# A change to a kernel

A Trainium2 kernel in raw Bass. Each change is traced through the code before it is run; then its result is given, and at the end why.

## The inputs

From the reference program:

~~~python
D_MODEL = 1024
BATCH = 1
SEQ = 256
DEPTH = 1
GRID_W = 64
CTX_LEN = 256
N_HEADS = 4
D_KEY = D_MODEL // 2
D_VAL = D_MODEL
HEAD_K = D_KEY // N_HEADS
HEAD_V = D_VAL // N_HEADS
DECAY_RANK = 16
DECAY_TAU = 16.0
CHUNK = 64
D_CONV = D_MODEL
CONV_W = 3
D_FF = ((-(-8 * D_MODEL // 3)) + 255) // 256 * 256
EPS = 1e-6
IN_SPLITS = (D_KEY, D_KEY, D_VAL, D_VAL, 2 * DECAY_RANK, D_CONV, D_CONV, D_CONV, D_MODEL, D_MODEL)
N_IN = sum(IN_SPLITS)
Q_BLOCK = 128
D_FF_2 = 2816
FFN_RES_WEIGHT = 0.5
ADA_SUBLAYERS = 3
ADA_WIDTH = ADA_SUBLAYERS * 3 * D_MODEL
MLA_HEADS = 8
MLA_Q_RANK = 256
MLA_KV_RANK = 128
MLA_NOPE = 64
MLA_ROPE = 32
MLA_V = 64
ROPE_THETA = 10000.0
CA_HEADS = 8
CA_HEAD_DIM = 64
CA_LEFT_CHUNKS = 8
CA_BAND = CA_LEFT_CHUNKS + 1
MAX_REL_DIST = 256
CA_WIDTH = CA_HEADS * CA_HEAD_DIM
MLA_OUT_WIDTH = MLA_HEADS * MLA_V
W_IN_COLS = MLA_Q_RANK + MLA_KV_RANK + MLA_ROPE + 3 * CA_WIDTH + 2 * D_MODEL
NEG_INF = -1e30
_drawn_inputs = setup_inputs
def setup_inputs(seed=0):
    out = dict(first_inputs(seed))
    for name, value in second_inputs(seed + 1).items():
        if name != "x":
            out[name + "_2"] = value
    return out
def setup_inputs(seed=0):
    import zlib
    import numpy as np
    out = dict(_drawn_inputs(seed))
    spreads = {}
    factors = {'ctx': 2.909,
     'c_ctx': 4.092,
     'b_ada': 4.261,
     'g_mix': 6.292,
     'w_dec_up': 3.168,
     'b_dec': 38.377,
     'g_head': 64.0,
     'g_ffn': 29.118,
     'g_final': 2.794,
     'mla_q_norm_2': 8.0,
     'mla_kv_norm_2': 3.252,
     'rel_bias_2': 4.617,
     'ffn2_norm_2': 3.999}
    for name, (base, spread) in spreads.items():
        noise = np.random.default_rng([zlib.crc32(name.encode()), seed]).standard_normal(out[name].shape)
        drawn = base * np.exp(spread * noise) if base else spread * noise
        out[name] = __import__('jax').numpy.asarray(drawn.astype(out[name].dtype))
    for name, factor in factors.items():
        out[name] = (out[name] * factor).astype(out[name].dtype)
    return out
~~~

## The kernel

This version passes the check below. Parts that the changes do not touch are left out, as marked.

~~~python
import math
from contextlib import ExitStack
import concourse.bass as bass
from concourse import mybir
F32 = mybir.dt.float32
F32R = mybir.dt.float32r
U32 = mybir.dt.uint32
I32 = mybir.dt.int32
ALU = mybir.AluOpType
ACT = mybir.ActivationFunctionType
AX = mybir.AxisListType
P = 128
D = 1024
T = 256
TT = T // P
KD = D // P
EPS = 1e-6
H1, HK, HV = 4, 128, 256
RANK = 16
# ... lines 20 to 29 left out
UC = 256
RING = 3
# ... lines 32 to 34 left out
P1 = ([("dd", 0)] + [("k", n) for n in range(2)] + [("v", n) for n in range(4)] + [("q", n) for n in range(2)]
# ... lines 36 to 45 left out
DUAL = ("dd", "k", "v")
U_K, U_V, U_Q, U_CB = (P1.index((s, 0)) for s in ("k", "v", "q", "cb"))
TOKEN_MAJOR = ("v", "g", "mix_out", "ql", "kl", "cv", "out2")
def unit_banks(base, plan):
# ... lines 50 to 56 stand in the diff
            b = [0, 1, 2, 3]
        elif kind in ("bra", "brb"):
# ... lines 59 to 66 left out
BANKS1, BEFORE1 = unit_banks(0, P1)
# ... lines 68 to 71 left out
    for kind, _ in plan:
        if kind in DVE_EVACS:
# ... lines 74 to 86 left out
ADA = []
# ... lines 88 to 102 left out
GATE_UNITS = [0, 12, 24, 36, 48]
NORM_UNITS = {2: (4, 8), 3: (16, 20), 4: (28, 32), 5: (40, 44)}
VEC = {"g_mix": 0, "g_ffn": 8, "ffn1_norm_2": 16, "mix_norm_2": 24, "ffn2_norm_2": 32,
       "b_dec": 40, "w_conv": 48, "mla_q_norm_2": 72, "mla_kv_norm_2": 74}
NVEC = 75
PARTIAL = {2: 0, 5: 2}
BROWS = 48 + 72
ADA2_STEP = [1, 3, 5, 7]
def build(nc, a, out):
    with ExitStack() as ctx:
        def sb(name, shape, dt=F32):
            return ctx.enter_context(nc.sbuf_tensor(name, shape, dt))
        def sem(name):
            return ctx.enter_context(nc.semaphore(name))
        X = sb("X", [P, TT, D])
        raw = [sb(f"raw{i}", [P, KD * UC]) for i in range(RING)]
        whi = [sb(f"whi{i}", [P, KD * UC], F32R) for i in range(RING)]
        wlo = [sb(f"wlo{i}", [P, KD * UC], F32R) for i in range(RING)]
        ada_raw = sb("ada_raw", [P, KD, UC])
        A_both = sb("A_both", [P, KD, 2, T], F32R)
        A_hi, A_lo = A_both[:, :, 0, :], A_both[:, :, 1, :]
        B_hi = sb("B_hi", [P, KD, T], F32R)
        B_lo = sb("B_lo", [P, KD, T], F32R)
# ... lines 126 to 129 left out
        bank = [twin[i // 2][:, i % 2, :] for i in range(8)]
        def at(kb, words):
            return arena[:, int(kb * KB):int(kb * KB) + words]
        def at3(kb, *shape):
            n = math.prod(shape)
            v = at(kb, n)
            if len(shape) == 2:
                return v.rearrange("p (a b) -> p a b", a=shape[0])
            if len(shape) == 3:
                return v.rearrange("p (a b c) -> p a b c", a=shape[0], b=shape[1])
            return v
        ident = at(85, P)
# ... lines 142 to 149 left out
        vec = cols(80)
        bcol = cols(BROWS)
        c3 = cols(KD, 3)
        shift = cols(2, KD)
        scale = cols(2, KD)
# ... lines 155 to 165 left out
        acc = at(0, 20 * UC)
        GR = at(20, D)
        ada0 = [at3(8 * j, KD, UC) for j in range(8)]
        ctxX = at3(64, TT, D)
# ... lines 170 to 176 stand in the diff
        v_c = at3(32, TT, D)
        sigb = at3(32, KD, T)
        qT1 = at3(40, H1, T)
        kT1 = at3(44, H1, T)
# ... lines 181 to 196 left out
        T0, T1 = at(81, 512), at(83, 512)
        yT = X[:, :, :].rearrange("p t d -> p (t d)").rearrange("p (k t) -> p k t", k=KD)
        Xf = X[:, :, :].rearrange("p t d -> p (t d)")
        cbS = [Xf[:, 0:512], at(77, 512)]
# ... lines 201 to 209 stand in the diff
        aF, bF = at(60, 512), at(62, 512)
        xg = at3(44, TT, D)
        qf = at3(24, TT, H2, QH)
        kf = at3(30, TT, H2, QH)
# ... lines 214 to 223 left out
        U = at(72, 2048)
# ... lines 225 to 242 left out
        landed = [sem(f"landed{i}") for i in range(RING)]
        hi_ready = sem("hi_ready")
        lo_ready = sem("lo_ready")
        unit_used = sem("unit_used")
        act_evac = sem("act_evac")
# ... lines 248 to 258 left out
        vec_in = sem("vec_in")
        x_in = [sem("x_in0"), sem("x_in1")]
        dec_in = sem("dec_in")
        xr_in = sem("xr_in")
        u_in = sem("u_in")
# ... lines 264 to 271 stand in the diff
        as_mm = sem("as_mm")
        as_done = sem("as_done")
# ... lines 274 to 278 left out
        xn_done = sem("xn_done")
        tr_done = sem("tr_done")
        h_done = sem("h_done")
        h_dve = sem("h_dve")
        hhi_done = sem("hhi_done")
        hlo_done = sem("hlo_done")
# ... lines 285 to 394 left out
        def cview(w, c0, n=UC):
            return w.rearrange("(k p) n -> p k n", p=P)[:, :, c0:c0 + n]
        def unit_source(kind, n):
            w1, w2 = a["w_in"][0], a["w_in_2"][0]
            first = {"dd": (w1, DD0), "k": (w1, K0), "v": (w1, V0), "q": (w1, Q0), "g": (w1, G0), "cb": (w1, CB0),
                     "cc": (w1, CC0), "ch": (w1, CHH0), "ga": (w1, GA0), "gb": (w1, GB0),
                     "conv_out": (a["w_conv_out"][0], 0), "gla_out": (a["w_gla_out"][0], 0),
                     "mix_out": (a["w_mix_out"][0], 0), "ql": (w2, QL0), "kl": (w2, KL0), "cq": (w2, CQ0),
                     "ck": (w2, CK0), "cv": (w2, CV0), "ga2": (w2, SA0), "gb2": (w2, SB0),
# ... lines 404 to 410 stand in the diff
                return cview(a["mla_w_ukv_2"][0], 0, 1024), 1, 1024
            w = a["w_branch_a_2"][0] if kind == "bra" else a["w_branch_b_2"][0]
            return cview(w, 512 * n, 512), 4, 512
        ffn_w = [(a["w_ffn_in"][0], a["w_ffn_out"][0]), (a["ffn1_w_in_2"][0], a["ffn1_w_out_2"][0]),
                 (a["ffn2_w_in_2"][0], a["ffn2_w_out_2"][0])]
        def ada_source(n):
            blk, c0 = ADA[n]
            w = a["w_ada"][0] if blk == 0 else a["w_ada_2"][0]
            return w.rearrange("(p k) n -> p k n", k=KD)[:, :, c0:c0 + UC]
        tok = "o (t p) d -> p (o t) d"
        block = ctx.enter_context(nc.Block())
        @block.sync
        def _(sp):
            def load_unit(u, kind, n):
                src, k, w = unit_source(kind, n)
                if u >= RING:
                    sp.wait_ge(lo_ready, u - RING + 1)
                dst = raw[ring(u)][:, 0:k * w].rearrange("p (k w) -> p k w", k=k)
                sp.dma_start(dst, src).then_inc(landed[ring(u)], 16)
# ... lines 430 to 432 left out
            def load_ffn(f):
# ... lines 434 to 445 left out
                def step(i, m):
# ... lines 447 to 449 left out
                    if f < 2:
                        n0 = NADA1 + NADAF * f
                        blk, c0 = ADA[n0 + m]
                        w = (a["w_ada"] if blk == 0 else a["w_ada_2"])[0].rearrange("(p k) n -> p k n", k=KD)
                        if n0 == NADA1 and m == 0:
                            sp.wait_ge(*ada_done(n0 - 1))
                        else:
                            sp.wait_ge(ada_mac, lin(KD, i, KD * ada_order(n0)))
                        sp.dma_start(ada_raw[:], w[:, :, piece(UC, i, c0 - UC * m, UC)]).then_inc(ada_landed, 16)
# ... lines 459 to 461 left out
                load(u0 + 1, 0, w_in[:, :, DFF:DFF + UC], KD)
                step(0, 0)
                feed_forward_steps(sp, f, step)
                load(u0 + 3 * NF - 1, 0, w_out[:, 2 * (NF - 1):2 * NF, :], 2)
# ... lines 466 to 488 stand in the diff
            load_ffn(0)
            sp.wait_ge(x_ready, 2)
            for q, name in enumerate(("g_final", "final_norm_2")):
                if q == 0:
                    sp.dma_start(finrow[q], a[name].partition_broadcast(P)).then_inc(fin_in, 16)
            rb = a["rel_bias_2"]
            sp.dma_start(U, bass.AP(tensor=rb.tensor, offset=129 * H2, ap=[[H2, P], [1, T * H2]])).then_inc(u_in, 16)
# ... lines 496 to 501 left out
            sp.wait_ge(x_ready, 6)
            sp.dma_start(finrow[1], a["final_norm_2"].partition_broadcast(P)).then_inc(fin_in, 16)
            yv = out.rearrange(tok, p=P)
            for t in range(TT):
                sp.wait_ge(out_done, t + 1)
                sp.dma_start(yv[:, t, 0:512], XN[:, t, 0:512]).then_inc(stored, 16)
                sp.wait_ge(out_act, t + 1)
                sp.dma_start(yv[:, t, 512:D], XN[:, t, 512:D]).then_inc(stored, 16)
            sp.wait_ge(stored, 64)
        def hidden_part(v, m):
# ... lines 512 to 521 stand in the diff
            return {0: 6, 3: 2}.get(r, 4)
        def h_count(n, k):
            return 4 + 4 * (n - 2) + 2 * (k // 4) + k % 2 + 1
        def norm_count(n, k):
# ... lines 526 to 533 stand in the diff
            return 3 if j % 2 and j < NJ - 2 else 6
# ... lines 535 to 550 left out
        def _(pool):
            n_chain = [0]
            def link(ins):
                n_chain[0] += 1
                ins.then_inc(pool_chain, 1)
                pool.wait_ge(pool_chain, n_chain[0])
# ... lines 557 to 565 left out
            def norm(n):
                for t in range(TT):
                    c = 2 * n + t
                    pool.wait_ge(sq_done, c + 1)
                    root(rstd[:, c:c + 1], ss[:, c:c + 1], D).then_inc(rstd_done, 1)
# ... lines 571 to 605 left out
            def load_ada(n):
# ... lines 607 to 613 stand in the diff
                dst = acc[:, UC * ada_pos(n):UC * ada_pos(n) + UC]
                pool.wait_ge(*ada_landing(n))
                v = ada_raw
                link(nc.gpsimd.tensor_tensor(v[:], v[:], c3[:, :, s:s + 1].to_broadcast([P, KD, UC]), ALU.mult))
                link(nc.gpsimd.tensor_tensor(v[:, 0:4, :], v[:, 0:4, :], v[:, 4:8, :], ALU.add))
                link(nc.gpsimd.tensor_tensor(v[:, 0:2, :], v[:, 0:2, :], v[:, 2:4, :], ALU.add))
                nc.gpsimd.tensor_tensor(dst, v[:, 0, :], v[:, 1, :], ALU.add).then_inc(ada_sum, 1)
            nc.gpsimd.memset(mhalf, -0.5)
# ... lines 622 to 629 stand in the diff
            nc.gpsimd.memset(causal[0], 1.0)
# ... lines 631 to 640 left out
            nc.gpsimd.memset(msk64.rearrange("p (c j) -> p c j", j=CH)[:, :, 0:1], 0.0).then_inc(consts, 1)
# ... lines 642 to 647 stand in the diff
                adapt(n)
# ... lines 649 to 681 left out
        def _(act):
            n_chain = [0]
            def link(ins):
                n_chain[0] += 1
                ins.then_inc(act_chain, 1)
                act.wait_ge(act_chain, n_chain[0])
            def run(o, i, f=ACT.Copy, **kw):
                return nc.scalar.activation(o, i, f, **kw)
            def split(u, i=0):
                if isinstance(i, int) and u + 3 * i >= UNITS:
                    return
                act.wait_ge(landed[ring(u)], landings(u, i))
                if not isinstance(i, int) or u + 3 * i >= RING:
                    act.wait_ge(unit_used, lin(3, i, u - RING + 1))
                run(whi[ring(u)][:], raw[ring(u)][:]).then_inc(hi_ready, 1)
# ... lines 697 to 713 left out
            def piece_squares(f):
                for t in range(TT):
                    for x in range(2):
# ... lines 717 to 720 left out
                        if f == 0:
                            act.wait_ge(xg_piece, j + 1)
# ... lines 723 to 755 stand in the diff
                        affine(k, h).then_inc(h_done, 1)
                        act.wait_ge(h_done, h_count(n, k))
# ... lines 758 to 763 stand in the diff
            def evac1(u):
                kind, n = P1[u]
                eng, count = EV1[u]
                b = BANKS1[u]
                act.wait_ge(unit_used, u + 1)
# ... lines 769 to 776 stand in the diff
                elif kind == "v":
                    run(v_l[:, :, UC * n:UC * n + UC], b3[0])
                    run(v_c[:, :, UC * n:UC * n + UC], b3[1]).then_inc(act_evac, 1)
                elif kind == "q":
                    run(qT1[:, two, :], b3[0], scale=float(HK) ** -0.5).then_inc(act_evac, 1)
                elif kind in ("cb", "cc"):
                    if n >= 2:
                        act.wait_ge(v_done, n - 1)
                    run((cbS if kind == "cb" else ccS)[n % 2], bank[b[0]][:]).then_inc(act_evac, 1)
                elif kind == "conv_out":
                    run(yT[:, two, :], b3[0]).then_inc(act_evac, 1)
# ... lines 788 to 848 left out
            def gla_front(u):
# ... lines 850 to 858 left out
                    soft_part(2)
# ... lines 860 to 869 stand in the diff
                if slot in (2, 3, 4):
# ... lines 871 to 894 left out
                def high(i, m):
                    act.wait_ge(prod_done, lin(1, i, n0 + 1))
                    run(hidden_part(B_hi, m), hF).then_inc(fhi_done, 1)
# ... lines 898 to 910 left out
            def second():
# ... lines 912 to 955 left out
                for n2 in range(N2):
# ... lines 957 to 972 left out
                    for half in range(2):
# ... lines 974 to 979 left out
                        if slot is not None and slot < NJ:
                            j = slot
                            kind, t, heads = JOBS[j]
                            K = P * (t + 1)
# ... lines 984 to 1007 left out
            def merge_high(kk, m):
# ... lines 1009 to 1012 left out
                run(B_hi[:, k:k + 2, :], b[:].rearrange("p (m t) -> p m t", m=2)).then_inc(ohi_done, 1)
            act.wait_ge(c_in, 48)
            run(c3.rearrange("p k s -> p s k"), craw, ACT.Silu).then_inc(c_silu, 1)
            act.wait_ge(vec_tr, 1)
# ... lines 1017 to 1037 stand in the diff
                    conv_tap(P1[u - 1][1])
                if P1[u - 2][0] == "ch":
                    conv_high(P1[u - 2][1])
# ... lines 1041 to 1063 left out
        def _(pe):
            def mm(o, l, r, start, stop, **kw):
                return nc.tensor.matmul(o, l, r, start=start, stop=stop, **kw)
            def three(o, w, x, stat_w, first, last, **kw):
                (wh, wl), (xh, xl) = w, x
                for j, (p, q) in enumerate(((wh, xh), (wh, xl), (wl, xh))):
                    l, r = (p, q) if stat_w else (q, p)
                    ins = mm(o, l, r, first and j == 0, last and j == 2, **kw)
                return ins
            def step_product(u, o, x, half, token_major, k, start, w0=None, check=True):
                s = ring(u)
                wh = whi[s][:].rearrange("p (k w) -> p k w", k=KD)
                wl = wlo[s][:].rearrange("p (k w) -> p k w", k=KD)
                ms = slice(P * half, P * half + P)
                if token_major:
                    w, xx = (wh[:, k, :], wl[:, k, :]), (x[0][:, k, ms], x[1][:, k, ms])
                else:
                    ws = ms if w0 is None else slice(w0, w0 + P)
                    w, xx = (wh[:, k, ws], wl[:, k, ws]), (x[0][:, k, :], x[1][:, k, :])
                return three(o, w, xx, not token_major, start, k == KD - 1, skip_group_check=not check)
            def product(u, o, x, half, token_major, w0=None):
                for k in range(KD):
# ... lines 1086 to 1094 stand in the diff
                                               k == 0 and half == 0, w0, False)
                return ins
            A, B = (A_hi, A_lo), (B_hi, B_lo)
            def keep_warm(b, count):
                for _ in range(count):
# ... lines 1100 to 1117 stand in the diff
                            ins = nc.tensor.transpose(bank[norm_bank(n, b)][:, c:c + P], src[:, t, P * k:P * k + P],
# ... lines 1119 to 1126 stand in the diff
                pe.wait_ge(gr_in, 16 * (r + 1))
                for x in range(2):
                    c = UC * ada_pos(g0) + 512 * x
                    ins = mm(bank[gate_bank(r) + x][:], ones[:], acc[:, c:c + 512], True, True)
                ins.then_inc(gr_mm, 1)
            def shift_and_scale(n, b):
                pe.wait_ge(*ada_done(NORM_UNITS[n][1] + 3))
                for x in range(2):
                    for k in range(KD):
                        c = UC * ada_pos(NORM_UNITS[n][x]) + P * k
                        ins = mm(bank[b][:, KD * x + k:KD * x + k + 1], acc[:, c:c + P], one, True, True)
                ins.then_inc(as_mm, 1)
# ... lines 1139 to 1213 left out
            def between_chunks(g):
# ... lines 1215 to 1217 left out
                for t in range(TT):
                    for h in range(2):
                        for c in (2 * t, 2 * t + 1):
                            S = state(g, order.index(c))
                            off = CH * (c % 2)
                            ins = mm(bank[2 * t + p][off:off + CH, HV * h:HV * h + HV],
                                     q3[:, h, CH * c:CH * c + CH], S[:, HV * h:HV * h + HV], False, True,
                                     skip_group_check=True)
                ins.then_inc(ox_mm, 1)
            def gla(u, half):
                if (u, half) == (U_K, 0):
                    decay_products(0)
                    decay_products(1)
# ... lines 1231 to 1241 stand in the diff
                slot = 2 * (u - U_Q) + half
                if slot in (0, 1):
                    pe.wait_ge(act_evac, EV1[U_Q - 1][1])
                    ctx_state(2 * slot)
                    ctx_state(2 * slot + 1)
                if slot in (2, 3, 4):
                    chunk_state(0, slot - 2)
                    chunk_state(1, slot - 2)
                if slot == 5:
                    scores(0)
                    scores(1)
                if slot == 6:
                    inside_chunks(0)
                    inside_chunks(1)
                if slot in (7, 8):
                    between_chunks(slot - 7)
                if slot in (9, 10, 11):
                    chunk_state(2, slot - 9)
                    chunk_state(3, slot - 9)
                if slot == 12:
                    scores(2)
                    scores(3)
                if slot == 13:
                    inside_chunks(2)
                    inside_chunks(3)
                if slot in (14, 15):
                    between_chunks(slot - 12)
# ... lines 1269 to 1327 left out
            def second():
                def job(slot):
                    if slot < NJ:
                        kind, t, heads = JOBS[slot]
                        K = P * (t + 1)
# ... lines 1333 to 1433 left out
            def after_half(n2, half, job, out_group):
# ... lines 1435 to 1446 left out
                if g is not None:
# ... lines 1448 to 1456 left out
                    src = qf if g < 4 else kf
# ... lines 1458 to 1464 left out
                if slot is not None:
                    if slot == 0:
                        pe.wait_ge(qk_sb, 8)
                        pe.wait_ge(act_evac, EV2[P2.index(("ukv", 0))][1])
# ... lines 1469 to 1508 stand in the diff
                    continue
                for half in range(2):
# ... lines 1511 to 1515 left out
                    if half:
                        ins.then_inc(unit_used, 1)
# ... lines 1518 to 1539 left out
        def _(dve):
            n_chain = [0]
            def link(ins):
                n_chain[0] += 1
                ins.then_inc(dve_chain, 1)
                dve.wait_ge(dve_chain, n_chain[0])
            def tt(o, x, y, op):
                return nc.vector.tensor_tensor(o, x, y, op)
            def ts(o, x, s1, s2, op0, op1=ALU.bypass):
                if s2 is None:
                    return nc.vector.tensor_scalar(o, x, s1, None, op0)
                return nc.vector.tensor_scalar(o, x, s1, s2, op0, op1)
            def stt(o, x, sc, y, op0, op1):
                return nc.vector.scalar_tensor_tensor(out=o, in0=x, scalar=sc, in1=y, op0=op0, op1=op1)
            def rest(o, x, hi):
                return tt(o, x, hi.bitcast(F32), ALU.subtract)
            def split(u, i=0):
                if isinstance(i, int) and u + 3 * i >= UNITS:
                    return
                dve.wait_ge(hi_ready, lin(3, i, u + 1))
                rest(wlo[ring(u)][:], raw[ring(u)][:], whi[ring(u)][:]).then_inc(lo_ready, 1)
            def adapt(n, i, dst, blk):
# ... lines 1562 to 1564 left out
                for k in range(KD):
                    if k:
                        dve.wait_ge(ada_mac, lin(KD, i, KD * ada_order(n) + k))
                        ins = stt(dst, ada_raw[:, k, :], c3[:, k, s:s + 1], dst, ALU.mult, ALU.add)
                    else:
# ... lines 1570 to 1582 stand in the diff
                ins.then_inc(as_done, 1)
# ... lines 1584 to 1589 left out
            def norm(n):
                src, dst = (ctxX if n == 0 else xg if n == 3 else X), norm_source(n)
                for t in range(TT):
# ... lines 1593 to 1608 stand in the diff
                def low(k):
                    dve.wait_ge(hhi_done, norm_count(n, k))
# ... lines 1611 to 1617 stand in the diff
                low(1)
                low(2)
# ... lines 1620 to 1644 left out
            def evac1(u):
# ... lines 1646 to 1672 left out
                elif kind == "gla_out":
                    T = (T0, T1)[n % 2]
# ... lines 1675 to 1686 left out
            def residual(u, n, b, count, old):
                T = (T0, T1)[n % 2].rearrange("p (t d) -> p t d", t=TT)
# ... lines 1689 to 1852 left out
                def low(i, m):
                    dve.wait_ge(fhi_done, lin(1, i, n0 + 1))
                    rest(hidden_part(B_lo, m), hF, hidden_part(B_hi, m)).then_inc(flo_done, 1)
# ... lines 1856 to 1908 left out
            def second():
# ... lines 1910 to 2050 left out
                        gate_row(3)
                        dve.wait_ge(gr_done, 4)
# ... lines 2053 to 2075 stand in the diff
                    conv(P1[u - 1][1])
                if P1[u - 2][0] == "ch":
                    conv_low(P1[u - 2][1])
# ... lines 2079 to 2131 left out
~~~

## The check

Each version is built for the chip and then run in the instruction-level simulator with its race detector on. The run must end, and the outputs must be finite and agree with the reference within bounds. A version can fail by a data race, a semaphore race, a deadlock, NaN or inf, wrong values, a read of memory that it has not written, or a refusal by the build. The simulator fills memory that was never written with NaN and refuses most reads of bytes that still belong to an earlier tile.

## Change 1, to the kernel above

~~~diff
--- before.py
+++ after.py
@@ -50,7 +50,7 @@
     banks, held, before = [], {}, []
     for n, (kind, m) in enumerate(plan):
         if n == 0:
-            b = [0, 7] if kind == "dd" else [0]
+            b = [0]
         elif kind in DUAL:
             b = [4, 7] if n % 2 == 0 else [5, 6]
         elif kind in ("uq", "ukv"):
@@ -170,7 +170,6 @@
         craw = at3(81, 3, KD)
         vrows = at(82, P)
         brows = at(82.5, P)
-        arow = ada_raw[0:2, :, :].rearrange("p a b -> p (a b)")
         ddT = arena[0:2 * RANK, 20 * KB:22 * KB].rearrange("p (s t) -> p s t", s=2)
         v_l = at3(24, TT, D)
         on = v_l
@@ -201,9 +200,9 @@
         ccS = [Xf[:, 512:1024], at(79, 512)]
         uS, yS = Xf[:, 1024:1536], Xf[:, 1536:2048]
         finrow = [at(52, D), at(56, D)]
+        start_h = [[at(8 * q + 2 * s, 512).rearrange("p (k t) -> p k t", k=2) for q in range(4)] for s in range(2)]
         XN = at3(24, TT, D)
         HF = at3(32, KD, T)
-        HF1 = [at3(0, KD, T), at3(8, KD, T)]
         sF = at(40, 512)
         hF = at(42, 512)
         yF = [at(44 + 2 * n, 512) for n in range(4)]
@@ -264,8 +263,8 @@
         pos_in = sem("pos_in")
         gr_in = sem("gr_in")
         ident_done = sem("ident_done")
-        ada0_mm = sem("ada0_mm")
-        ada0_row = sem("ada0_row")
+        start_cols = sem("start_cols")
+        start_mod = sem("start_mod")
         consts = sem("consts")
         vec_tr = sem("vec_tr")
         vec_done = sem("vec_done")
@@ -404,7 +403,8 @@
                      "out2": (a["w_out_2"][0], 0)}
             if kind in first:
                 w, c0 = first[kind]
-                return cview(w, c0 + UC * n), KD, UC
+                width = P if kind == "dd" else UC
+                return cview(w, c0 + UC * n, width), KD, width
             if kind == "uq":
                 return cview(a["mla_w_uq_2"][0], 0, 768), 2, 768
             if kind == "ukv":
@@ -466,23 +466,29 @@
             for s, name in enumerate(("c", "c_ctx", "c_2")):
                 src = a[name] if name == "c_ctx" else a[name].rearrange("o n -> (o n)")
                 sp.dma_start(craw[:, s, :], src.rearrange("(p k) -> p k", k=KD)).then_inc(c_in, 16)
-            for j in range(8):
-                if j == 2:
-                    for name, r0 in VEC.items():
-                        v = a[name]
-                        n = math.prod(v.shape) // P
-                        src = bass.AP(tensor=v.tensor, offset=0, ap=[[P, n], [1, P]])
-                        sp.dma_start(vrows[r0:r0 + n, :], src).then_inc(vec_in, 16)
-                    for name, r0, n in (("b_ada", 0, 48), ("b_ada_2", 48, 72)):
-                        src = bass.AP(tensor=a[name].tensor, offset=0, ap=[[P, n], [1, P]])
-                        sp.dma_start(brows[r0:r0 + n, :], src).then_inc(vec_in, 16)
+            def load_start(j):
                 sp.dma_start(ada0[j], a["w_ada"][0].rearrange("(p k) n -> p k n", k=KD)[:, :, UC * j:UC * j + UC])\
                     .then_inc(start_ada[j], 16)
-                if j == 3:
-                    sp.dma_start(ctxX, a["ctx"].rearrange(tok, p=P)).then_inc(x_in[0], 16)
-                    sp.dma_start(X[:], a["x"].rearrange(tok, p=P)).then_inc(x_in[1], 16)
+            load_start(0)
+            sp.dma_start(ctxX, a["ctx"].rearrange(tok, p=P)).then_inc(x_in[0], 16)
+            for name, r0 in VEC.items():
+                v = a[name]
+                n = math.prod(v.shape) // P
+                src = bass.AP(tensor=v.tensor, offset=0, ap=[[P, n], [1, P]])
+                sp.dma_start(vrows[r0:r0 + n, :], src).then_inc(vec_in, 16)
+            for name, r0, n in (("b_ada", 0, 48), ("b_ada_2", 48, 72)):
+                src = bass.AP(tensor=a[name].tensor, offset=0, ap=[[P, n], [1, P]])
+                sp.dma_start(brows[r0:r0 + n, :], src).then_inc(vec_in, 16)
+            load_start(4)
+            sp.dma_start(X[:], a["x"].rearrange(tok, p=P)).then_inc(x_in[1], 16)
+            load_start(1)
+            load_unit(0, *P1[0])
+            load_unit(1, *P1[1])
+            for j in (5, 2, 6, 3, 7):
+                load_start(j)
             for u, (kind, n) in enumerate(P1):
-                load_unit(u, kind, n)
+                if u >= 2:
+                    load_unit(u, kind, n)
                 if (kind, n) == ("gla_out", 0):
                     sp.wait_ge(on_done, 8)
                     sp.dma_start(Xr, a["x"].rearrange(tok, p=P)).then_inc(xr_in, 16)
@@ -512,10 +518,14 @@
             return v[:, 2 * (m % 3):2 * (m % 3) + 2, :].rearrange("p a b -> p (a b)")
         def norm_source(n):
             return ctxX if n == 0 else X[:] if n == 1 else XN
+        def dd_part(v):
+            return v[:, 0:KD * P].rearrange("p (k w) -> p k w", k=KD)[:, :, 0:2 * RANK]
         def norm_dest(n):
             return (B_hi, B_lo) if n == 0 else (A_hi, A_lo)
+        def start_turned(n, q):
+            return 2 * n + q + 1 if q < 2 else 2 * q + n + 1
         def norm_bank(n, b):
-            return {0: (4, 5, 6, 0), 1: (1, 2, 3, 4), 2: (5, 6, 7, 2), 5: (4, 6, 7, 2)}.get(n, (4, 5, 6, 2))[b]
+            return {0: (1, 2, 1, 2), 1: (4, 7, 4, 7), 2: (5, 6, 7, 2), 5: (4, 6, 7, 2)}.get(n, (4, 5, 6, 2))[b]
         def column_bank(n):
             return 7 if n in (3, 4) else 3
         def gate_bank(r):
@@ -526,8 +536,6 @@
             return 8 + 8 * (n - 2) + k + 1
         def low_count(n):
             return 8 * n
-        def norm_fp32(n):
-            return HF1[n] if n < 2 else HF
         def head_group(n2, half):
             return {6: half, 7: 2 + half, 8: 4 + half, 9: 6 + half}.get(n2)
         def score_bank(j):
@@ -607,7 +615,7 @@
                 if n:
                     pool.wait_ge(*ada_done(n - 1))
                 else:
-                    pool.wait_ge(as_mm, 1)
+                    pool.wait_ge(start_cols, 4)
                 pool.dma_start(ada_raw[:], ada_source(n)).then_inc(ada_landed_p, 16)
             def adapt(n):
                 s = 0 if ADA[n][0] == 0 else 2
@@ -622,8 +630,6 @@
             link(nc.gpsimd.memset(ident, 0.0))
             nc.gpsimd.affine_select(out=ident, in_=ident, compare_op=ALU.not_equal, fill=1.0, base=0,
                                     pattern=[[-1, P]], channel_multiplier=1).then_inc(ident_done, 1)
-            norm(0)
-            norm(1)
             nc.gpsimd.memset(one, 1.0)
             nc.gpsimd.memset(ones[:], 1.0)
             nc.gpsimd.memset(ones256, 1.0)
@@ -642,6 +648,8 @@
             pool.dma_start(ghb, a["g_head"][0].partition_broadcast(P)).then_inc(gh_in, 16)
             for d in range(2):
                 pool.dma_start(wdec[RANK * d:RANK * d + RANK, d, :], a["w_dec_up"][0, d]).then_inc(dec_in, 16)
+            norm(0)
+            norm(1)
             load_ada(0)
             pool.wait_ge(hlo_done, 16)
             for n in range(8):
@@ -723,33 +731,11 @@
                             run(at(32 + 2 * j, 512), xg[:, t, cs], ACT.Square, scale=float(D) ** -0.5,
                                 accum_out=part8[:, 4 + j:5 + j]).then_inc(sqg_piece, 1)
             def modulate(n):
-                s = 1 if n == 0 else 0
-                h, (hi, lo) = norm_fp32(n), norm_dest(n)
-                act.wait_ge(as_done, max(1, n))
+                h, (hi, lo) = HF, norm_dest(n)
+                act.wait_ge(as_done, n - 1)
                 def affine(k, o):
                     return run(o[:, k, :], bank[norm_bank(n, k // 2)][:, k % 2 * T:k % 2 * T + T], ACT.Identity,
-                               bias=shift[:, s, k:k + 1], scale=scale[:, s, k:k + 1])
-                def high(b):
-                    if n == 1:
-                        act.wait_ge(h_dve, b + 1)
-                    else:
-                        act.wait_ge(h_done, b + 1)
-                    run(hi[:, 2 * b:2 * b + 2, :], h[:, 2 * b:2 * b + 2, :]).then_inc(hhi_done, 1)
-                if n == 1:
-                    for b in range(4):
-                        high(b)
-                    return
-                if n == 0:
-                    for b in range(4):
-                        act.wait_ge(tr_done, b + 1)
-                        for k in (2 * b, 2 * b + 1):
-                            ins = affine(k, h)
-                        ins.then_inc(h_done, 1)
-                        if b in (0, 2):
-                            high(b // 2)
-                    high(2)
-                    high(3)
-                    return
+                               bias=shift[:, 0, k:k + 1], scale=scale[:, 0, k:k + 1])
                 for k in range(KD):
                     if k % 4 < 2:
                         act.wait_ge(tr_done, 4 * n + k // 2 + 1)
@@ -758,6 +744,19 @@
                     else:
                         act.wait_ge(h_dve, h_count(n, k))
                     run(hi[:, k, :], h[:, k, :]).then_inc(hhi_done, 1)
+            def start_quarter(q):
+                h, ks = start_h[1][q], slice(2 * q, 2 * q + 2)
+                act.wait_ge(start_mod, q + 1)
+                act.wait_ge(tr_done, start_turned(0, q))
+                for m in range(2):
+                    k = 2 * q + m
+                    ins = run(h[:, m, :], bank[norm_bank(0, q)][:, T * m:T * m + T], ACT.Identity,
+                              bias=shift[:, 1, k:k + 1], scale=scale[:, 1, k:k + 1])
+                ins.then_inc(h_done, 1)
+                act.wait_ge(h_done, q + 1)
+                run(B_hi[:, ks, :], h).then_inc(hhi_done, 1)
+                act.wait_ge(h_dve, q + 1)
+                run(A_hi[:, ks, :], start_h[0][q]).then_inc(hhi_done, 1)
             def conv_high(n):
                 act.wait_ge(v_done, n + 1)
                 run(B_hi[:, 2 * n:2 * n + 2, :], uS.rearrange("p (m t) -> p m t", m=2)).then_inc(vhi_done, 1)
@@ -769,8 +768,7 @@
                 two = slice(2 * n, 2 * n + 2)
                 b3 = [bank[x][:].rearrange("p (m t) -> p m t", m=2) for x in b]
                 if kind == "dd":
-                    run(ddT[:, 0], b3[0][0:2 * RANK, 0])
-                    run(ddT[:, 1], b3[1][0:2 * RANK, 0]).then_inc(act_evac, 1)
+                    run(ddT, b3[0][0:2 * RANK]).then_inc(act_evac, 1)
                 elif kind == "k":
                     run(kT1[:, two, :], b3[0])
                     run(kTc[:, two, :], b3[1]).then_inc(act_evac, 1)
@@ -860,10 +858,10 @@
                 if u == U_V:
                     decays(2)
                     decays(3)
-                if u == U_V + 2:
+                if u == U_V + 3:
                     for g in range(4):
                         ctx_key_tokens(g)
-                if u == U_V + 3:
+                if u == U_Q:
                     for g in range(4):
                         key_tokens(g)
             def gla_step(slot):
@@ -1017,21 +1015,19 @@
             run(vec[:, 0:NVEC], bank[6][:, 0:NVEC])
             run(bcol, bank[6][:, P:P + BROWS]).then_inc(vec_done, 1)
             squares(0)
-            act.wait_ge(ada0_mm, 1)
-            run(arow[:, 0:512], bank[0][0:2, :]).then_inc(ada0_row, 1)
             squares(1)
-            for b in range(1, 4):
-                if b == 3:
-                    split(0)
-                    split(1)
-                act.wait_ge(ada0_mm, b + 1)
-                run(arow[:, 512 * b:512 * b + 512], bank[b][0:2, :]).then_inc(ada0_row, 1)
-            modulate(0)
-            modulate(1)
+            act.wait_ge(landed[0], 16)
+            run(dd_part(whi[0]), dd_part(raw[0])).then_inc(hi_ready, 1)
+            start_quarter(0)
+            split(1)
+            start_quarter(1)
+            start_quarter(2)
+            split(2)
+            start_quarter(3)
             for u in range(N1):
                 if u:
                     evac1(u - 1)
-                split(u + 2)
+                    split(u + 2)
                 gla_front(u)
                 gla_step(2 * (u - 1 - U_Q) + 1)
                 if P1[u - 1][0] == "ch":
@@ -1086,9 +1082,9 @@
                     ins = step_product(u, o, x, half, token_major, k, k == 0, w0)
                 return ins
             def first_product(u, o, x, halves, token_major, low, before, w0=None):
-                each = 1 if low is hlo_done and before >= low_count(2) else 2
+                each = 1 if low is hlo_done else 2
                 for b in range(KD // each):
-                    pe.wait_ge(low, before + (2 * b + 2 if low is hlo_done and each == 2 else b + 1))
+                    pe.wait_ge(low, before + b + 1)
                     for half in range(halves):
                         for k in range(each * b, each * b + each):
                             ins = step_product(u, o[:, T * half:T * half + T], x, half, token_major, k,
@@ -1100,18 +1096,11 @@
                     mm(bank[b][:, 0:P], ones[:], ones[:], True, True)
             def norm(n):
                 src = norm_source(n)
-                if n >= 2:
-                    shift_and_scale(n, column_bank(n))
+                shift_and_scale(n, column_bank(n))
                 for t in range(TT):
                     for b in range(4):
                         if b == 0:
                             pe.wait_ge(xn_done, 2 * n + t + 1)
-                        if n == 0 and t == 0 and b == 2:
-                            pe.wait_ge(vec_done, 1)
-                        if n == 0 and t == 0 and b == 3:
-                            pe.wait_ge(ada0_row, 1)
-                        if n == 1 and t == 0 and b == 3:
-                            pe.wait_ge(h_done, 1)
                         for kk in range(2):
                             k = 2 * b + kk
                             c = T * kk + P * t
@@ -1119,8 +1108,7 @@
                                                       ident)
                         if t == TT - 1:
                             ins.then_inc(tr_done, 1)
-                if n >= 2:
-                    keep_warm({2: 4, 5: 5}.get(n, 3), 3)
+                keep_warm({2: 4, 5: 5}.get(n, 3), 3)
             def gate(r):
                 g0 = GATE_UNITS[r]
                 pe.wait_ge(*ada_done(g0 + 3))
@@ -1231,11 +1219,11 @@
                 if (u, half) == (U_K + 1, 0):
                     decay_products(2)
                     decay_products(3)
-                if (u, half) == (U_V + 2, 0):
+                if (u, half) == (U_V + 3, 0):
                     pe.wait_ge(ek_done, 4)
                     for g in range(4):
                         turn_keys(g, Eb[g], ktc_tr)
-                if (u, half) == (U_V + 3, 0):
+                if (u, half) == (U_V + 3, 1):
                     for g in range(4):
                         pe.wait_ge(ktc_sb, g + 1)
                         turn_keys(g, Lb[g], kt_tr)
@@ -1469,40 +1457,95 @@
                     job(slot)
                     if slot in (13, 14):
                         out_group(0, slot - 13)
+            def start_columns(j):
+                x, q = divmod(j, 4)
+                if q and x == 0:
+                    pe.wait_ge(start_mod, q)
+                pe.wait_ge(start_ada[j], 16)
+                for m in range(2):
+                    c = 2 * (KD * x + 2 * q + m)
+                    for k in range(KD):
+                        ins = mm(bank[3][:, c:c + 2], ada0[j][:, k, P * m:P * m + P], c3[:, k, 0:2],
+                                 k == 0, k == KD - 1)
+                if x:
+                    ins.then_inc(start_cols, 1)
+            def start_turn(n, *quarters):
+                src = norm_source(n)
+                for t in range(TT):
+                    pe.wait_ge(xn_done, 2 * n + t + 1)
+                    for q in quarters:
+                        if q >= 2:
+                            pe.wait_ge((h_done, h_dve)[n], q - 1)
+                        for m in range(2):
+                            k = 2 * q + m
+                            c = T * m + P * t
+                            ins = nc.tensor.transpose(bank[norm_bank(n, q)][:, c:c + P], src[:, t, P * k:P * k + P],
+                                                      ident)
+                        if t == TT - 1:
+                            ins.then_inc(tr_done, 1)
+            def decay_part(q):
+                wh, wl = dd_part(whi[0]), dd_part(wlo[0])
+                if q == 0:
+                    pe.wait_ge(lo_ready, 1)
+                    pe.wait_ge(vec_done, 1)
+                for s, x in ((1, B), (0, A)):
+                    pe.wait_ge(hlo_done, 4 * q + (2 if s else 4))
+                    for k in (2 * q, 2 * q + 1):
+                        ins = three(bank[0][0:2 * RANK, T * s:T * s + T], (wh[:, k, :], wl[:, k, :]),
+                                    (x[0][:, k, :], x[1][:, k, :]), True, k == 0 and s == 1, k == KD - 1,
+                                    skip_group_check=True)
+                if q == 3:
+                    ins.then_inc(unit_used, 1)
+            def key_part(q):
+                if q == 0:
+                    pe.wait_ge(lo_ready, 2)
+                    pe.wait_ge(vec_done, 1)
+                b = BANKS1[1]
+                for x, o in ((B, bank[b[1]]), (A, bank[b[0]])):
+                    for half in range(2):
+                        for k in (2 * q, 2 * q + 1):
+                            ins = step_product(1, o[:, T * half:T * half + T], x, half, False, k,
+                                               k == 0 and half == 0, None, False)
+                if q == 3:
+                    ins.then_inc(unit_used, 1)
             pe.wait_ge(c_silu, 1)
-            for j in range(8):
-                if j == 4:
-                    pe.wait_ge(ident_done, 1)
-                    pe.wait_ge(vec_in, 16 * (len(VEC) + 2))
-                    nc.tensor.transpose(bank[6][:, 0:NVEC], vrows[0:NVEC, :], ident[0:NVEC, 0:NVEC])
-                    nc.tensor.transpose(bank[6][:, P:P + BROWS], brows[0:BROWS, :], ident[0:BROWS, 0:BROWS])\
-                        .then_inc(vec_tr, 1)
-                if j == 6:
-                    norm(0)
-                pe.wait_ge(start_ada[j], 16)
-                for k in range(KD):
-                    ins = mm(bank[j // 2][0:2, UC * (j % 2):UC * (j % 2) + UC], c3[:, k, 0:2], ada0[j][:, k, :],
-                             k == 0, k == KD - 1)
-                if j % 2:
-                    ins.then_inc(ada0_mm, 1)
-            for k in range(16):
-                if k % 4 == 0:
-                    pe.wait_ge(ada0_row, k // 4 + 1)
-                ins = nc.tensor.transpose(bank[7][:, 2 * k:2 * k + 2], arow[:, P * k:P * k + P], ident[0:2, 0:2])
-            ins.then_inc(as_mm, 1)
-            norm(1)
+            start_columns(0)
+            pe.wait_ge(ident_done, 1)
+            pe.wait_ge(vec_in, 16 * (len(VEC) + 2))
+            nc.tensor.transpose(bank[6][:, 0:NVEC], vrows[0:NVEC, :], ident[0:NVEC, 0:NVEC])
+            nc.tensor.transpose(bank[6][:, P:P + BROWS], brows[0:BROWS, :], ident[0:BROWS, 0:BROWS])\
+                .then_inc(vec_tr, 1)
+            start_columns(4)
+            start_turn(0, 0, 1)
+            start_columns(1)
+            start_turn(1, 0, 1)
+            decay_part(0)
+            start_columns(5)
+            key_part(0)
+            start_columns(2)
+            start_turn(0, 2)
+            start_turn(1, 2)
+            decay_part(1)
+            start_columns(6)
+            key_part(1)
+            start_columns(3)
+            start_turn(0, 3)
+            start_turn(1, 3)
+            start_columns(7)
+            decay_part(2)
+            key_part(2)
+            decay_part(3)
+            key_part(3)
+            gla(U_K, 0)
             for u, (kind, n) in enumerate(P1):
+                if u < 2:
+                    continue
                 b = BANKS1[u]
                 if kind == "mix_out" and n == 0:
                     gate(0)
                 pe.wait_ge(lo_ready, u + 1)
                 wait_banks(u, BEFORE1[u], EV1)
                 x = B if kind in ("conv_out", "gla_out") else A
-                if kind == "dd":
-                    for x, low in ((1, 0), (0, 8)):
-                        ins = first_product(u, bank[b[x]], (A, B)[x], 1, False, hlo_done, low, 0)
-                    ins.then_inc(unit_used, 1)
-                    continue
                 first = {"conv_out": (vlo_done, 0), "gla_out": (onlo_done, 0), "mix_out": (mglo_done, 0)}
                 if kind in first and n == 0:
                     first_product(u, bank[b[0]], x, 2, kind in TOKEN_MAJOR, *first[kind]).then_inc(unit_used, 1)
@@ -1570,13 +1613,9 @@
                         ins = ts(dst, ada_raw[:, k, :], c3[:, k, s:s + 1], None, ALU.mult)
                     ins.then_inc(ada_mac, 1)
             def columns(n, b, gain, bias0, src):
-                dve.wait_ge(as_mm, max(1, n))
+                dve.wait_ge(as_mm, n - 1)
                 for s in src:
-                    if n < 2:
-                        v = bank[b][:, 0:32].rearrange("p (k s) -> p k s", s=2)
-                        sh, sc = v[:, 0:KD, s], v[:, KD:2 * KD, s]
-                    else:
-                        sh, sc = bank[b][:, 0:KD], bank[b][:, KD:2 * KD]
+                    sh, sc = bank[b][:, 0:KD], bank[b][:, KD:2 * KD]
                     tt(shift[:, s, :], sh, bcol[:, bias0:bias0 + KD], ALU.add)
                     link(tt(scale[:, s, :], sc, bcol[:, bias0 + KD:bias0 + 2 * KD], ALU.add))
                     ins = stt(scale[:, s, :], scale[:, s, :], 1.0, vec[:, gain:gain + KD], ALU.add, ALU.mult)
@@ -1593,16 +1632,37 @@
                     c = 2 * n + t
                     dve.wait_ge(rstd_done, c + 1)
                     ts(dst[:, t, :], src[:, t, :], rstd[:, c:c + 1], None, ALU.mult).then_inc(xn_done, 1)
+            def start_columns(q):
+                k = slice(2 * q, 2 * q + 2)
+                v = bank[3][:, 0:32].rearrange("p (x k s) -> p x s k", x=2, s=2)
+                both = [P, 2, 2]
+                dve.wait_ge(start_cols, q + 1)
+                if q == 0:
+                    dve.wait_ge(vec_done, 1)
+                tt(shift[:, :, k], v[:, 0, :, k], bcol[:, 2 * q:2 * q + 2].unsqueeze(1).to_broadcast(both), ALU.add)
+                c = KD + 2 * q
+                link(tt(scale[:, :, k], v[:, 1, :, k], bcol[:, c:c + 2].unsqueeze(1).to_broadcast(both), ALU.add))
+                g = VEC["g_mix"] + 2 * q
+                stt(scale[:, :, k], scale[:, :, k], 1.0, vec[:, g:g + 2].unsqueeze(1).to_broadcast(both),
+                    ALU.add, ALU.mult).then_inc(start_mod, 1)
+            def start_quarter(q):
+                ks = slice(2 * q, 2 * q + 2)
+                start_columns(q)
+                dve.wait_ge(start_mod, q + 1)
+                dve.wait_ge(tr_done, start_turned(1, q))
+                for m in range(2):
+                    k = 2 * q + m
+                    ins = ts(start_h[0][q][:, m, :], bank[norm_bank(1, q)][:, T * m:T * m + T],
+                             scale[:, 0, k:k + 1], shift[:, 0, k:k + 1], ALU.mult, ALU.add)
+                ins.then_inc(h_dve, 1)
+                for s, (hi, lo) in ((1, (B_hi, B_lo)), (0, (A_hi, A_lo))):
+                    dve.wait_ge(hhi_done, 2 * q + (1 if s else 2))
+                    rest(lo[:, ks, :], start_h[s][q], hi[:, ks, :]).then_inc(hlo_done, 2)
             def affine(n, k):
-                return ts(norm_fp32(n)[:, k, :], bank[norm_bank(n, k // 2)][:, k % 2 * T:k % 2 * T + T],
+                return ts(HF[:, k, :], bank[norm_bank(n, k // 2)][:, k % 2 * T:k % 2 * T + T],
                           scale[:, 0, k:k + 1], shift[:, 0, k:k + 1], ALU.mult, ALU.add)
-            def low(n, b):
-                h, (hi, lo) = norm_fp32(n), norm_dest(n)
-                dve.wait_ge(hhi_done, 4 * n + b + 1)
-                k = slice(2 * b, 2 * b + 2)
-                rest(lo[:, k, :], h[:, k, :], hi[:, k, :]).then_inc(hlo_done, 2)
             def norm_low(n):
-                h, (hi, lo) = norm_fp32(n), norm_dest(n)
+                h, (hi, lo) = HF, norm_dest(n)
                 def own(k):
                     dve.wait_ge(tr_done, 4 * n + k // 2 + 1)
                     affine(n, k).then_inc(h_dve, 1)
@@ -1611,7 +1671,7 @@
                     if k % 4 >= 2:
                         dve.wait_ge(h_dve, h_count(n, k))
                     rest(lo[:, k, :], h[:, k, :], hi[:, k, :]).then_inc(hlo_done, 1)
-                dve.wait_ge(as_done, n)
+                dve.wait_ge(as_done, n - 1)
                 own(2)
                 low(0)
                 own(3)
@@ -2053,23 +2113,20 @@
                 evac2(N2 - 1)
             norm(0)
             norm(1)
-            split(0)
-            dve.wait_ge(vec_done, 1)
-            columns(0, 7, VEC["g_mix"], 0, (0, 1))
-            for b in range(4):
-                low(0, b)
-                dve.wait_ge(tr_done, 4 + b + 1)
-                for k in (2 * b, 2 * b + 1):
-                    ins = affine(1, k)
-                ins.then_inc(h_dve, 1)
-            for b in range(4):
-                low(1, b)
+            dve.wait_ge(hi_ready, 1)
+            rest(dd_part(wlo[0]), dd_part(raw[0]), dd_part(whi[0])).then_inc(lo_ready, 1)
+            start_quarter(0)
             split(1)
+            start_quarter(1)
+            start_quarter(2)
+            split(2)
+            start_quarter(3)
             for u in range(N1):
                 if u:
                     evac1(u - 1)
                 gla_step(2 * (u - 1 - U_Q) + 1)
-                split(u + 2)
+                if u:
+                    split(u + 2)
                 gla_front(u)
                 gla_step(2 * (u - U_Q))
                 if P1[u - 1][0] == "ch":
~~~

### Trace

1. Hunks in order.
   - `unit_banks`: dd takes `[0]`, formerly `[0, 7]`.
   - `arow` and `HF1` go; `start_h` arrives at arena 8q+2s KB.
   - Semaphores `ada0_mm` and `ada0_row` become `start_cols` and `start_mod`.
   - dd is loaded 128 wide.
   - SP order changes: units 0 and 1 load before five of the ada0 blocks.
   - Helpers: `dd_part`, `start_turned`, `norm_bank` for 0 and 1.
   - Pool: `load_ada(0)` waits `start_cols` 4; `norm(0)` and `norm(1)` move below the constants.
   - ACT: `modulate` reduced, `start_quarter` added, dd evacuation in one op, key token steps one unit later.
   - PE: quartered start; `turn_keys` moved half a unit or a unit later; units 0 and 1 leave the loop.
   - DVE: `start_columns` and `start_quarter` added; `as_mm`/`as_done` waits become n-1.

2. Start columns, bank 3. PE writes `c = 2*(KD*x + 2*q + m)`: j=0 gives columns 0..3, j=4 gives 16..19, j=7 gives 28..31. DVE views columns as (x k s), so column 16x+2k+s; this agrees, with s=0 for c and s=1 for c_ctx. `shift[:, :, k]`, `v[:, 0, :, k]` and the broadcast bias are all [P,2,2]. Bias 2q and 8+2q match the shift and scale halves of the first 2048 columns. Only one PSUM input is used per DVE op.

3. Can PE write bank 3 during a DVE read? `start_columns(1)` waits `start_mod` 1, (2) waits 2, (3) waits 3; j=5,6,7 follow those in PE order. DVE reads q only after `start_cols` q+1, which follows both writes. Each `start` clears bits over the bank but leaves data, per the Trainium skill's PSUM page, and every two-column group finishes before the next starts. The `start_mod` increment sits on the `stt`, behind both reads in a strict FIFO. Ordered.

4. `start_h`. q=2, s=1 sits at 18..20 KB, inside `ada0[2]` (16..24). Both writers wait `start_mod` 3, which rests on `start_cols` 3, after PE read `ada0[2]`. ddT at 20..22 KB is disjoint, and is written only after `unit_used` 1, behind `start_columns(7)`. v_l at 24 KB covers q=3's buffers, but its evacuation follows units gated by `hlo_done` 16. Pool's `acc` writes also wait `hlo_done` 16.

5. Transposes. Increments occur as (0,0)=1, (0,1)=2, (1,0)=3, (1,1)=4, (0,2)=5, (1,2)=6, (0,3)=7, (1,3)=8; `start_turned` returns these exactly. Is bank 1 rewritten at q=2 while ACT reads q=0? PE waits `h_done` 1, raised by ACT's last read; q=3 on bank 2 waits 2. For n=1, banks 4 and 7 wait `h_dve` 1 and 2. The total of 8 matches the later `4*n` counts at n=2.

6. Quarter handshake. ACT raises `hhi_done` to 2q+1 (B) and 2q+2 (A); DVE waits just those. `hlo_done` goes 4q+2 then 4q+4, ending at 16 = `low_count(2)`. DVE reading its own `start_h[0][q]` is covered: `hhi_done` 2q+2 implies ACT passed `h_dve` q+1. ACT's own read waits `h_done` q+1. DVE's scale read waits `start_mod` q+1. Totals of 4 for `h_done` and `h_dve` and 8 for `hhi_done` keep `h_count` and `norm_count` valid. Dropping one `as_mm` and one `as_done` matches n-1.

7. Decay product. `bank[0][0:32]`: s=1, k=0 carries start and clears quadrant 0's bits for the whole bank, so s=0's first matmul overwrites columns 0..255. No other matmul goes to bank 0 before q=3 in the printed start. Evacuation takes [32,2,256] into ddT, slot 0 from A, as formerly. The dd weights: SP fills 8×128 words, `dd_part` reads 32 of each 128; whi and wlo are written for the same slice.

8. Unit 1. `BANKS1[1]` = [5,6]; B goes to 6, A to 5, matching kT1 from 5 and kTc from 6. Bank 6 held the vector transposes; `key_part(0)` waits `vec_done`. Unit 2 takes [4,7], last read by DVE's affines, which precede `hlo_done` 16, already awaited by `decay_part(3)`. That closes the bank reuse.

9. Weight ring. `hi_ready`: dd 1, split(1) 2, split(2) 3, then split(3) at u=1, which waits `unit_used` 1. `lo_ready` mirrors it. `load_unit(3)` waits `lo_ready` 1. Nothing is split twice since `split(u+2)` is now under `if u`.

10. Deadlock walk. PE's `start_columns(1)` needs `start_mod` 1; DVE gets there after both norms and `hi_ready` 1, which need ACT squares, Pool rsqrt and landed loads. DVE quarter 0 then waits `tr_done` 3, issued next by PE. `key_part(0)` needs `lo_ready` 2: both split(1) calls sit after quarter 0. Middle: `start_columns(3)` needs `start_mod` 3, reached after `start_cols` 3 and DVE quarter 1, whose `tr_done` 4 is past. Last: quarter 3 needs `tr_done` 8, behind `h_dve` 2. It terminates. The removed waits on `as_mm` 1 and `ada0_row` went with their buffers, and `ada_raw` is no longer used as `arow`.

11. Pool. `norm(0)` now follows memsets and DMAs. Could one wait on something after the norm? The printed lines show none; lines 631 to 640 are left out.

12. `gla(U_K, 0)` after `key_part(3)`. `unit_used` 1 is already raised, so ACT's evac1(0) can run. `gla` for (U_K,1) and unit 0 does nothing in the printed body. Its banks are left out.

13. Key tokens. PE turns ctx keys at (U_V+3,0), then waits `ktc_sb` at (U_V+3,1); ACT makes them in `gla_front(U_V+3)`, which needs no completion of that unit. ACT's `key_tokens` at U_Q follows evac1(U_V+3), served by PE after half 1. No cycle. But slot 0's `act_evac` wait for `EV1[U_Q - 1]` formerly also followed `key_tokens` on ACT, and now does not. Would `ctx_state` write a bank ACT still reads? The bodies of `ctx_state`, `turn_keys` and any `kt_sb` wait are left out, so this stays open and names no fault.

14. Forecast: every count, bank and buffer of the new start closes. The riskiest new access is the q=2 transpose into bank 1, closed by `pe.wait_ge((h_done, h_dve)[n], q - 1)`. The remaining exposure is a PSUM race at the moved key tokens, in unseen lines. A pass is expected.

Verdict before the run: it passes the check (chance of passing: 70 in 100).

### Result

The version passed the check. It also gave the right result on a Trainium2 chip.

## Why change 1 passed

A near version failed with a data race:

~~~text
PsumBankConflict: PSUM bank conflict (core 0): DVE READ(twin1) and the earlier PE WRITE(twin1) both use PSUM bank 3, partitions 0-31, and nothing orders them: the earlier instruction is PE instruction #48 and engine DVE is only synchronized with PE instructions through #34.
Prior Instruction I-2371 :  PE Matmult out=[dt.float32@twin1_set+516:[[1024, 128], [1, 2]]] in=[dt.float32@arena_set+22103:[[22272, 128], [1, 2]], dt.float32@arena_set+3328:[[22272, 128], [1, 128]]] start_tensor_calc=False stop_tensor_calc=False tile_size=(128, 128) tile_position=(0, 0) 
[cut]
~~~

From that version to this one:

~~~diff
--- before.py
+++ after.py
@@ -1460,4 +1460,6 @@
             def start_columns(j):
                 x, q = divmod(j, 4)
+                if q and x == 0:
+                    pe.wait_ge(start_mod, q)
                 pe.wait_ge(start_ada[j], 16)
                 for m in range(2):
~~~

The riskiest place is PSUM bank 3, which holds all the shift and scale columns. PE fills it in pieces, and DVE reads each piece while later pieces are still to come. In `start_columns(j)`, j=0 and j=4 write columns 0..3 and 16..19. The second raises `start_cols` to 1, and DVE then reads them. The next PE piece, j=1, writes columns 4..7 of the same bank on the same partitions. Different columns do not help: by the Trainium skill's PSUM page, two engines collide by bank and quadrant, not by address.

The line that keeps it right is `pe.wait_ge(start_mod, q)` under `if q and x == 0`. `start_mod` is raised by DVE's `stt`, behind both of its bank reads. j=5, 6 and 7 follow j=1, 2 and 3 in PE order, so they need no wait of their own.

The near version lacks just this wait. Its message names a write at `twin1_set+516`, which is bank 3, column 4, from `arena_set+3328`, which is block 1, k=5. PE work before j=1 is 16 matmuls, 2 transposes, 16 matmuls and 8 transposes, 42 in all, so #48 is k=5 of j=1. DVE is synchronized through #34, the last matmul of j=4, which raises `start_cols` to 1.

The trace in hindsight. The forecast was right. Step 3 decided it: it asked whether PE can write bank 3 during a DVE read and closed that with the `start_mod` waits, exactly the lines the near version lacks. Step 14 ranked the q=2 transpose into bank 1 as the riskiest access; the run on record shows the bank 3 write failing without its wait, while no version without the `h_done` or `h_dve` wait was run. Steps 11, 12 and 13 left doubts on left-out lines: Pool work around the moved norms, the banks of `gla(U_K, 0)`, and `ctx_state` against the moved `key_tokens`. The simulator pass settles that its checks find no race or deadlock there; the separate chip run gave the right result.

To carry over. When a start phase is cut into pieces so that PE keeps writing a PSUM bank whose earlier columns another engine already reads, check that each later write to that bank and quadrant waits for the reader's completion, even where the columns differ.
